# A change to a kernel

A Trainium2 kernel in Tile. Each change is traced through the code before it is run; then its result is given, and at the end why.

## The inputs

From the reference program:

~~~python
D_MODEL = 1024
BATCH = 1
SEQ = 256
DEPTH = 1
DEC_BATCH = 1
DEC_SEQ = 2048
PAST_LEN = 128
EPS = 1e-6
CHUNK = 64
GLA_HEADS = 4
GLA_DK = 32
GLA_DV = 64
GLA_RANK = 16
GLA_GATE_NORM = 16.0
GLA_QK = GLA_HEADS * GLA_DK
GLA_V = GLA_HEADS * GLA_DV
GLA_COLS = 2 * GLA_QK + 2 * GLA_V + 2 * GLA_RANK
RWKV_HEADS = 4
RWKV_HD = 64
RWKV_W = RWKV_HEADS * RWKV_HD
RWKV_W_RANK = 64
RWKV_A_RANK = 64
RWKV_G_RANK = 128
RWKV_LN_EPS = 64e-5
RWKV_COLS = 3 * RWKV_W + 2 * RWKV_W_RANK + 2 * RWKV_A_RANK + RWKV_G_RANK
SSD_HEADS = 8
SSD_HD = 64
SSD_INNER = SSD_HEADS * SSD_HD
SSD_STATE = 128
SSD_GROUPS = 2
SSD_CONV = 5
SSD_CONV_CH = SSD_INNER + 2 * SSD_GROUPS * SSD_STATE
SSD_COLS = SSD_INNER + SSD_CONV_CH + 2 * SSD_HEADS
D_MIX = GLA_V + RWKV_W + SSD_INNER
D_IN = GLA_COLS + RWKV_COLS + SSD_COLS
D_FF = -(-8 * D_MODEL // (3 * 256)) * 256
kernel_name = 'hybrid_gla_rwkv7_ssd_bidir_encoder'
~~~

The reference program's inputs, by name, type and shape:

~~~text
x_prompt: float32 [1, 256, 1024]
x_sample: float32 [1, 2048, 1024]
norm_mix: float32 [1, 1024]
w_in: float32 [1, 1024, 3504]
w_out: float32 [1, 1024, 1024]
gla_a_up: float32 [1, 2, 16, 128]
gla_a_bias: float32 [1, 2, 128]
gla_norm: float32 [1, 64]
rwkv_mu: float32 [1, 1152]
rwkv_w0: float32 [1, 2, 256]
rwkv_w_up: float32 [1, 2, 64, 256]
rwkv_a0: float32 [1, 2, 256]
rwkv_a_up: float32 [1, 2, 64, 256]
rwkv_g_up: float32 [1, 128, 256]
rwkv_k_k: float32 [1, 256]
rwkv_k_a: float32 [1, 256]
rwkv_r_k: float32 [1, 256]
rwkv_ln_g: float32 [1, 256]
rwkv_ln_b: float32 [1, 256]
ssd_conv_w: float32 [1, 5, 1024]
ssd_conv_b: float32 [1, 1024]
ssd_dt_bias: float32 [1, 2, 8]
ssd_A_log: float32 [1, 2, 8]
ssd_D: float32 [1, 8]
ssd_norm: float32 [1, 512]
norm_ffn: float32 [1, 1024]
ffn_gate: float32 [1, 1024, 2816]
ffn_up: float32 [1, 1024, 2816]
ffn_down: float32 [1, 2816, 1024]
final_norm: float32 [1024]
~~~

## The kernel

This version passes the check below. Parts that the changes do not touch are left out, as marked.

~~~python
from contextlib import ExitStack
import numpy as np
import concourse.bass as bass
import concourse.tile as tile
from concourse import mybir
F32 = mybir.dt.float32
# ... lines 7 to 12 stand in the diff
DRAM = bass.MemoryType.DRAM
P = 128
D = 1024
KD = D // P
DFF = 2816
FT = DFF // P
TB = 256
GS = 512
EPS = 1e-6
# ... lines 22 to 25 left out
def constants():
    a = np.arange(128)
    c = np.arange(64)
    ident = np.eye(128, dtype=np.float32)
    le = (a[:, None] <= a[None, :]).astype(np.float32)
    ge = (a[:, None] >= a[None, :]).astype(np.float32)
    gt = (a[:, None] > a[None, :]).astype(np.float32)
    lt = (a[:, None] < a[None, :]).astype(np.float32)
    blk = (a[:, None] // 64 == a[None, :] // 64).astype(np.float32)
    ones = np.ones((128, 128), np.float32)
    j, t = c[:, None], c[None, :]
    no = np.zeros((64, 64), bool)
# ... lines 38 to 64 stand in the diff
CF, CF_AT, CI, CI_AT = constants()
class Encoder:
    def __init__(self, ctx, tc, ins, y_prompt, y_sample):
        self.ctx, self.tc, self.nc, self.ins = ctx, tc, tc.nc, ins
        self.Lp, self.Ls = ins["x_prompt"].shape[1], ins["x_sample"].shape[1]
        self.NT = self.Lp + self.Ls
        self.NB = self.NT // TB
        self.yp, self.ys = y_prompt, y_sample
        self.flip = 0
        pool = lambda n, b, **k: ctx.enter_context(tc.tile_pool(name=n, bufs=b, **k))
        self.cp = pool("const", 1)
# ... lines 76 to 84 stand in the diff
        (eng or self.nc.vector).tensor_tensor(out=out, in0=a, in1=b, op=op)
    def ts(self, out, a, s1, s2=None, op0=ALU.mult, op1=ALU.add, eng=None):
        e = eng or self.nc.vector
        if s2 is None:
            e.tensor_scalar(out=out, in0=a, scalar1=s1, scalar2=None, op0=op0)
        else:
            e.tensor_scalar(out=out, in0=a, scalar1=s1, scalar2=s2, op0=op0, op1=op1)
    def stt(self, out, a, s, b, op0, op1, eng=None):
        (eng or self.nc.vector).scalar_tensor_tensor(out=out, in0=a, scalar=s, in1=b, op0=op0, op1=op1)
    def act(self, out, in_, f, **k):
        self.nc.scalar.activation(out=out, in_=in_, func=f, **k)
    def copy(self, out, in_, eng):
        if eng == "a":
            self.nc.scalar.activation(out=out, in_=in_, func=AF.Copy)
        elif eng == "p":
            self.nc.gpsimd.tensor_copy(out=out, in_=in_)
        else:
            self.nc.vector.tensor_copy(out=out, in_=in_)
    def mm(self, out, lhsT, rhs, start=True, stop=True, tp=None):
        self.nc.tensor.matmul(out, lhsT=lhsT, rhs=rhs, start=start, stop=stop, tile_position=tp)
    SLOT = {"gp": "b9", "av0": "b9", "av1": "b9x", "acc0": "b4a", "acc1": "b4b", "acc2": "b4c", "acc3": "b4d", "gate": "b4e",
# ... lines 106 to 112 stand in the diff
    def m(self, shape, tag, dt=F32, bufs=1):
        if tag in self.SLOT:
            tag, bufs = self.SLOT[tag], 1
        self.uid = getattr(self, "uid", 0) + 1
        return self.mp.tile(shape, dt, tag=tag, name=f"{tag}_{self.uid}", bufs=bufs)
    def ps(self, pool, tag):
        self.uid = getattr(self, "uid", 0) + 1
        return pool.tile([P, 512], F32, tag=tag, name=f"{tag}_{self.uid}")
    def bc(self, ap, axis, n):
        a = ap.unsqueeze(axis)
        s = list(a.shape)
        s[axis] = n
        return a.to_broadcast(s)
    def setup(self):
# ... lines 127 to 151 stand in the diff
        self.ts(self.hmu[:], self.mu[:], 0.5)
        w0 = col("w0", ins["rwkv_w0"][0].rearrange("d (t p) -> p (d t)", p=P), 4)
        a0 = col("a0", ins["rwkv_a0"][0].rearrange("d (t p) -> p (d t)", p=P), 4)
# ... lines 155 to 160 left out
        self.oka = cp.tile([P, 2], F32, name="oka")
        self.ts(self.oka[:], self.ka[:], -1.0, 1.0)
        self.rk = col("rkp", chan("rwkv_r_k"), 2)
# ... lines 164 to 186 stand in the diff
        self.cb = cp.tile([P, 8], F32, name="cbh")
        self.ts(self.cb[:], cb[:], 0.5)
        self.dtb = row("dtb", ins["ssd_dt_bias"][0].rearrange("d h -> (d h)"), 16)
        alog = row("alog", ins["ssd_A_log"][0].rearrange("d h -> (d h)"), 16)
        self.A = cp.tile([P, 16], F32, name="Aneg")
        self.act(self.A[:], alog[:], AF.Exp)
        self.ts(self.A[:], self.A[:], -1.0)
        self.sD = row("sD", ins["ssd_D"][0], 8)
        self.snorm = row("snorm", ins["ssd_norm"][0], 512)
        def const(v, name):
# ... lines 197 to 203 stand in the diff
        nc.vector.memset(self.m64[:, :, 0:1], 0.0)
# ... lines 205 to 222 stand in the diff
        if t < self.Lp:
# ... lines 224 to 230 stand in the diff
            kn = min(4, kt - k0)
            hi = self.wp.tile([P, 4, 256], F32R, tag="wh", name="wh", bufs=3)
            lo = self.wp.tile([P, 4, 256], F32R, tag="wl", name="wl", bufs=3)
            for j in range(0, kn, 2):
                raw = self.wp.tile([P, 2, 256], F32, tag="wr", name="wr", bufs=3)
                o = 0
                for ap, w in srcs:
                    with nc.allow_non_contiguous_dma(reason="column panel"):
# ... lines 239 to 268 stand in the diff
        for k in range(kt):
            for a, b in ((0, 0), (0, 1), (1, 0)):
                self.mm(ps, lhs(k, a), rhs(k, b), start=k == 0 and a + b == 0, stop=k == kt - 1 and a == 1)
    def evac(self, out, in_):
        self.flip += 1
# ... lines 274 to 280 stand in the diff
            self.acc3(ps[:rows, :n], lambda k, a: pan[k][a][:, c0:c0 + rows], lambda k, a: hT[a][:, k, :n], KD)
            ev = self.hp.tile([P, GS], F32, tag="ev", name="ev", bufs=2)
            self.evac(ev[:rows, :n], ps[:rows, :n])
            self.nc.sync.dma_start(out=dram[:rows, idx, t0:t0 + n], in_=ev[:rows, :n])
            c0 += rows
    def tok(self, lhs, pan, i, kt):
        ps = self.ps(self.dps, "d")
# ... lines 288 to 294 stand in the diff
            self.evac(ev[:, :256], ps)
# ... lines 296 to 318 stand in the diff
        o = a0 - (b * TB - h)
        self.nc.sync.dma_start(out=t[:, :, o:o + a1 - a0], in_=dram[:, :n, a0:a1])
# ... lines 321 to 328 left out
        pv = p[:, :, 0:258]
# ... lines 330 to 341 left out
        for dst, up, src, bias in ((sw, self.wup, 6, self.hw0), (sa, self.aup, 7, self.ha0)):
# ... lines 343 to 349 left out
        ps = self.ps(self.sps, "s")
# ... lines 351 to 355 left out
        cs = self.m([P, 16, 64], "b4c")
# ... lines 357 to 362 left out
        kn, sq = self.m([P, 2, 256], "b2a"), self.m([P, 2, 256], "b2b")
# ... lines 364 to 366 left out
        ps = self.ps(self.sps, "s")
# ... lines 368 to 381 left out
        ps = self.ps(self.sps, "s")
# ... lines 383 to 405 left out
        ps = [self.ps(self.sps, "s") for _ in range(2)]
# ... lines 407 to 414 left out
    def rwkv_local(self, q, d):
        nc = self.nc
        AR = q[0][:, 0:1024].rearrange("p (t c n) -> p t c n", t=2, c=4)
# ... lines 418 to 424 stand in the diff
                ps = self.ps(self.sps, "s")
                for cc in range(2):
                    for t in range(2):
# ... lines 428 to 435 stand in the diff
            ps = self.ps(self.sps, "s")
            for c in range(4):
                for t in range(2):
                    o = (2 * c + t) * 64
# ... lines 440 to 466 stand in the diff
        Y = self.ps(self.yps, "y")
        Yv = Y[:].rearrange("p (t n) -> p t n", t=2)
# ... lines 469 to 506 left out
    def gla_a(self, b, S):
        nc = self.nc
        p = self.m([P, 5, 256], "gp")
        t0 = b * TB
        nc.sync.dma_start(out=p[:, 0:2], in_=self.d_gl[:, 0:2, t0:t0 + TB])
# ... lines 512 to 518 stand in the diff
        la, ab = self.m([P, 2, 256], "g2a"), self.m([P, 2, 256], "g2b")
        for d in range(2):
            self.ts(la[:, d], pv[:, d], self.gb[:, d:d + 1], 0.0, ALU.add, ALU.min)
# ... lines 522 to 525 left out
        cs = self.m([P, 4, 128], "g2c")
        for d in range(2):
            self.scan(cs[:, 2 * d:2 * d + 2], self.m128, la[:, d])
        qg = self.m([P, 902], "qg")
# ... lines 530 to 552 left out
        self.tt(kd[:, 1], p[:, 1], xp[:, 1], ALU.mult)
        self.copy(qg[:, 512:768], qd[:, 1], "p")
# ... lines 555 to 561 stand in the diff
                self.tt(qx[d][:], self.bc(qd[:, d, cc], 1, 4), self.bc(self.c["hm"], 2, 128), ALU.mult, nc.gpsimd if d else None)
                self.mm(pp[:], kd[:, d, cc], qx[d][:].rearrange("p h n -> p (h n)"))
# ... lines 564 to 577 stand in the diff
                oh = Ov[64 * e:64 * e + 64, t]
# ... lines 579 to 585 stand in the diff
            self.copy(qg[:, 768 + 64 * c:832 + 64 * c], up[:, 64:128], "a")
            Se = self.m([P, 64], "gSe", bufs=2)
            self.ts(Se[:], S, sc[:, 1, c:c + 1], eng=nc.gpsimd)
# ... lines 589 to 593 left out
    def gla_b(self, b, S):
        nc = self.nc
        qg = self.m([P, 902], "qgb")
        nc.sync.dma_start(out=qg[:], in_=self.q_g[b][:])
        gt = self.m([P, 2, 256], "ggt")
        nc.sync.dma_start(out=gt[:], in_=self.d_gl[:, 2:4, b * TB:b * TB + TB])
        o = qg[:, 0:512].rearrange("p (t n) -> p t n", t=2)
        for c in (1, 0):
# ... lines 602 to 608 stand in the diff
            for h in range(4):
                t, e = h // 2, h % 2
                self.mm(Ov[64 * e:64 * e + 64, t], Sm[:], qx[:, h])
            self.tt(o[:, :, cc], Ov, o[:, :, cc], ALU.add)
            Se = self.m([P, 64], "gSe", bufs=2)
            self.ts(Se[:], S, qg[:, 898 + c:899 + c], eng=nc.gpsimd)
            Sn = self.m([P, 64], "gS", bufs=3)
            self.stt(Sn[:], qg[:, 768 + 64 * c:832 + 64 * c], qg[:, 896 + c:897 + c], Se[:], ALU.mult, ALU.add)
# ... lines 617 to 639 stand in the diff
        self.act(xc, y, AF.Tanh)
# ... lines 641 to 647 stand in the diff
        xr, dt, z, w, pl = sm("s0"), sm("s1"), sm("s2"), sm("s3"), sm("s4")
        self.tt(xr[:], ps[:, 0:32].rearrange("p (c n) -> p c n", c=2), self.bc(self.dtb[:], 1, 2), ALU.add)
# ... lines 650 to 665 left out
        for c in range(2):
            cc = slice(c * P, (c + 1) * P)
            S = self.ssd_chunk(b, c, cc, xc, dt, da, dd, S)
        return S
# ... lines 670 to 686 stand in the diff
        self.mm(ps[:, 16:24], self.c["gt"], f)
        self.mm(ps[:, 24:32], self.c["lt"], r)
        self.mm(ps[:, 32:48], self.c["ones"], da[:, c])
        ex = self.m([P, 48], "sex")
# ... lines 691 to 697 stand in the diff
        self.copy(cb[:].rearrange("p g n -> p (g n)"), cbp[:, 0:256], "a")
# ... lines 699 to 709 stand in the diff
                self.ts(G[:, 4 * g + h], self.c["le"], dd[:, c, 4 * g + h:4 * g + h + 1], dt[:, c, 8 + 4 * g + h:9 + 4 * g + h],
# ... lines 711 to 720 stand in the diff
        self.tt(yv, yo[:].rearrange("p (h n) -> p h n", h=8), self.bc(ex[:, 0:8], 2, 64), ALU.mult)
        self.tt(qs[:, 0:512], yd[:], qs[:, 0:512], ALU.add)
# ... lines 723 to 726 left out
        nc.scalar.dma_start(out=self.q_s[2 * b + c][:, 1040:1296].rearrange("p (g n) -> p g n", g=2), in_=xc[:, 6:8, cc])
        self.copy(qs[:, 1032:1040], ex[:, 40:48], "p")
        Sn = None
# ... lines 730 to 736 stand in the diff
                Sn = self.m([P, 8, 64], "sS", bufs=2)
                self.tt(Sn[:], S, self.bc(ex[:, 32:40], 2, 64), ALU.mult, nc.gpsimd)
                self.tt(Sn[:], up[:].rearrange("p (h n) -> p h n", h=8), Sn[:], ALU.add)
# ... lines 740 to 743 left out
    def ssd_b(self, b, c, S):
        nc = self.nc
        qs = self.m([P, 1040], "qsb")
        nc.sync.dma_start(out=qs[:], in_=self.q_s[2 * b + c][:, 0:1040])
        C = self.m([P, 256], "sC")
# ... lines 749 to 768 stand in the diff
        return tv, Sn[:]
    def zeros(self, shape, tag):
        t = self.m(shape, tag, bufs={"S": 4, "gS": 3, "sS": 2}[tag])
# ... lines 772 to 783 left out
    def pass_b(self, b, st):
        nc = self.nc
        t0 = b * TB
        mix = [self.m([P, KD, TB], f"mix{i}", F32R) for i in range(2)]
# ... lines 788 to 803 left out
        ps = self.ps(self.sps, "s")
# ... lines 805 to 808 left out
        sq = self.m([P, 2, 256], "b2a")
        self.tt(sq[:], y, y, ALU.mult, nc.gpsimd)
        ps = self.ps(self.sps, "s")
        for t in range(2):
            self.mm(ps[:, t * 256:(t + 1) * 256], self.c["blk"], sq[:, t])
        fl = sq[:].rearrange("p t n -> p (t n)")
        self.act(fl, ps[:], AF.Ln, scale=1.0 / 64, bias=self.kgn[:])
        self.act(fl, fl, AF.Exp, scale=-0.5)
# ... lines 817 to 823 left out
        for c in (1, 0):
            tv, st["s"] = self.ssd_b(b, c, st["s"])
            ps = self.ps(self.sps, "s")
# ... lines 827 to 844 stand in the diff
        f0 = 0
        for fn in [2] + [4] * ((FT - 2) // 4):
            av = [self.m([P, 4, GS], f"av{i}", F32R) for i in range(2)]
            for f in range(0, fn, 2):
                cs = slice((f0 + f) * P, (f0 + f + 2) * P)
                gate = self.m([P, 2, GS], "gate")
                for name in ("ffn_gate", "ffn_up"):
                    pan = self.panel([(ins[name][0][:, cs], 256)], KD)
                    for j in range(2):
# ... lines 854 to 870 stand in the diff
            self.stt(acc[i][:], acc[i][:], self.inv_rms(acc[i][:]), g[:], ALU.mult, ALU.mult)
            nc.scalar.dma_start(out=self.xrow(t0 + i * P)[1], in_=acc[i][:])
    def run(self):
        self.setup()
        prompt = [(t, min(GS, self.Lp - t)) for t in range(0, self.Lp, GS)]
        sample = [(t, min(GS, self.NT - t)) for t in range(self.Lp, self.NT, GS)]
        done, st, sb = 0, None, None
        def first(end):
            nonlocal done, st
            while done < self.NB:
                lo, hi = self.seq(done)
                need = (done + 1) * TB
                if need > end or (need == end and need != hi):
                    break
                if done * TB == lo:
                    st = self.states()
                self.pass_a(done, st)
# ... lines 888 to 915 stand in the diff
        "ssd_D", "ssd_norm", "norm_ffn", "ffn_gate", "ffn_up", "ffn_down", "final_norm"]
def build(inputs):
    from concourse import bacc
    nc = bacc.Bacc("TRN2", target_bir_lowering=False, num_devices=1)
    arrays, ins = {}, {}
# ... lines 921 to 923 left out
        ins[name] = nc.dram_tensor(f"in_{name}", a.shape, mybir.dt.from_np(a.dtype), kind="ExternalInput").ap()
# ... lines 925 to 934 left out
~~~

## The check

Each version is built for the chip and then run in the instruction-level simulator with its race detector on. The run must end, and the outputs must be finite and agree with the reference within bounds. A version can fail by a data race, a semaphore race, a deadlock, NaN or inf, wrong values, a read of memory that it has not written, or a refusal by the build. The simulator fills memory that was never written with NaN and refuses most reads of bytes that still belong to an earlier tile. Tile gives a tile its slot at its first write; tiles of one tag take their slots in the order in which the code first writes them, while other ready work may be reordered; a deadlock over slots is found when the kernel is built.

## Change 1, to the kernel above

~~~diff
--- before.py
+++ after.py
@@ -7,6 +7,7 @@
 F32R = mybir.dt.float32r
 BF16 = mybir.dt.bfloat16
 I8 = mybir.dt.int8
+I32 = mybir.dt.int32
 AF = mybir.ActivationFunctionType
 ALU = mybir.AluOpType
 PSUM = bass.MemoryType.PSUM
@@ -38,27 +39,20 @@
     mf = np.block([[no, j <= t], [j < t, j <= t]]).astype(np.float32)
     mb = np.block([[no, j >= t], [j > t, j > t]]).astype(np.float32)
     hm = (a[:, None] // 32 == np.arange(4)[None, :]).astype(np.float32)
-    m2f = np.tile((j + 1 == t) & (t % 2 == 1), (2, 1)).astype(np.float32)
-    m2b = np.tile((t + 1 == j) & (j % 2 == 1), (2, 1)).astype(np.float32)
     i64 = np.tile(np.eye(64, dtype=np.float32), (2, 1))
-    cf = [ident, le, ge, gt, lt, blk, ones, mf, mb, m2f, m2b, i64, hm]
-    names = ["ident", "le", "ge", "gt", "lt", "blk", "ones", "mf", "mb", "m2f", "m2b", "i64", "hm"]
+    cf = [ident, le, ge, gt, lt, blk, ones, mf, mb, i64, hm]
+    names = ["ident", "le", "ge", "gt", "lt", "blk", "ones", "mf", "mb", "i64", "hm"]
     where, off = {}, 0
     for n, x in zip(names, cf):
         where[n] = (off, x.shape[1])
         off += x.shape[1]
     ci, iwhere, ioff = [], {}, 0
-    for b in (2, 4, 8, 16):
+    for b in (1, 2, 4, 8, 16, 32):
         low = (j // (2 * b) == t // (2 * b)) & ((j // b) % 2 == 1) & ((t // b) % 2 == 0)
-        for n, x in ((f"t{b}f", low), (f"t{b}b", low.T)):
+        for n, x in ((f"w{b}f", low.T), (f"w{b}b", low)):
             ci.append(np.tile(x, (2, 1)).astype(np.float32))
             iwhere[n] = (ioff, 64)
             ioff += 64
-    low = (j >= 32) & (t < 32)
-    for n, x in (("w32f", low.T), ("w32b", low)):
-        ci.append(np.tile(x, (2, 1)).astype(np.float32))
-        iwhere[n] = (ioff, 64)
-        ioff += 64
     ci.append(gt.astype(np.float32))
     iwhere["gt"] = (ioff, 128)
     return np.concatenate(cf, 1), where, np.concatenate(ci, 1), iwhere
@@ -76,9 +70,10 @@
         self.wp = pool("weights", 2)
         self.hp = pool("dense", 1)
         self.mp = pool("mix", 1)
-        self.dps = pool("dps", 3, space=PSUM)
+        self.dps = pool("dps", 2, space=PSUM)
         self.sps = pool("sps", 2, space=PSUM)
-        self.cps = pool("cps", 2, space=PSUM)
+        self.aps = pool("aps", 2, space=PSUM)
+        self.cps = pool("cps", 1, space=PSUM)
         self.yps = pool("yps", 1, space=PSUM)
         self.dr = pool("dram", 1, space=DRAM)
     def tt(self, out, a, b, op, eng=None):
@@ -106,7 +101,7 @@
             "sG": "b4a", "srh0": "b4b", "srh1": "b4c", "sE": "b4d", "sxu": "b4e", "sxd": "b2b",
             "g2a": "b4a", "g2b": "b4b", "g2c": "b4c", "g2d": "b4d", "g2a2": "b4a", "g2b2": "b4b", "g2e": "b4e", "g2f": "b2a",
             "gP": "b4c", "gqx0": "b9x", "gqx1": "b4d", "gqxb": "b2b", "gsq": "b2a",
-            "qgb": "qg", "ggt": "gv", "qsb": "qs", "sz": "sxs", "TX": "BK", "N": "b2a", "sBt": "gkt", "sC": "scb"}
+            "qgb": "qg", "ggt": "gv", "qsb": "qs", "sz": "sxs", "X": "BK", "T": "b2a", "N": "qg", "sBt": "gkt", "sC": "scb", "sdr": "scb", "gth": "b2b", "sth": "b2a"}
     def scan(self, out, mask, x):
         self.nc.vector.tensor_tensor_scan(out=out.rearrange("p a b -> p (a b)"), data0=mask[:].rearrange("p a b -> p (a b)"),
                                           data1=x, initial=0.0, op0=ALU.mult, op1=ALU.add)
@@ -127,25 +122,40 @@
         nc, ins, cp = self.nc, self.ins, self.cp
         cf = cp.tile([P, CF.shape[1]], F32, name="cf")
         nc.sync.dma_start(out=cf[:], in_=ins["cf"])
+        self.c = {n: cf[:, o:o + w] for n, (o, w) in CF_AT.items()}
+        self.gain("norm_mix")
+        self.keps = cp.tile([P, 1], F32, name="keps")
+        nc.vector.memset(self.keps[:], EPS)
+        dr = lambda s, n: self.dr.tile(s, F32, name=n, tag=n)
+        self.d_rk = dr([P, 9, self.NT], "d_rk")
+        self.d_xb = dr([P, 8, self.NT], "d_xb")
+        self.d_gl = dr([P, 5, self.NT], "d_gl")
+        self.d_v = dr([self.NT, 256], "d_v")
+        self.d_z = dr([self.NT, 512], "d_z")
+        self.d_x2 = dr([self.NT, D], "d_x2")
+        self.q_r = [dr([P, 2056], f"q_r{b}") for b in range(self.NB)]
+        self.q_v = [dr([64, 1024], f"q_v{b}") for b in range(self.NB)]
+        self.q_o = [dr([P, 1536], f"q_o{b}") for b in range(self.NB)]
+        self.q_g = [dr([P, 902], f"q_g{b}") for b in range(self.NB)]
+        self.q_s = [dr([P, 1296], f"q_s{c}") for c in range(2 * self.NB)]
+    def setup_mixers(self):
+        nc, ins, cp = self.nc, self.ins, self.cp
         ci = cp.tile([P, CI.shape[1]], I8, name="ci")
         cw = self.hp.tile([P, D], F32, tag="x", name="x", bufs=2)
         nc.scalar.dma_start(out=cw[:, :CI.shape[1]], in_=ins["ci"])
         nc.vector.tensor_copy(out=ci[:], in_=cw[:, :CI.shape[1]])
-        self.c = {n: cf[:, o:o + w] for n, (o, w) in CF_AT.items()}
         self.ci = {n: ci[:, o:o + w] for n, (o, w) in CI_AT.items()}
         def col(name, ap, n, scale=None):
             t = cp.tile([P, n], F32, name=name)
             with nc.allow_non_contiguous_dma(reason="parameters by channel"):
-                nc.gpsimd.dma_start(out=t[:], in_=ap)
+                nc.scalar.dma_start(out=t[:], in_=ap)
             return t
         def row(name, ap, n):
             t = cp.tile([P, n], F32, name=name)
-            nc.gpsimd.dma_start(out=t[:], in_=ap.partition_broadcast(P))
+            nc.scalar.dma_start(out=t[:], in_=ap.partition_broadcast(P))
             return t
         chan = lambda n: ins[n][0].rearrange("(t p) -> p t", p=P)
         self.mu = col("mu", chan("rwkv_mu"), 9)
-        self.gmix = col("gmix", chan("norm_mix"), KD)
-        self.gffn = col("gffn", chan("norm_ffn"), KD)
         self.omu = cp.tile([P, 9], F32, name="omu")
         self.ts(self.omu[:], self.mu[:], -1.0, 1.0)
         self.hmu = cp.tile([P, 9], F32, name="hmu")
@@ -164,23 +174,23 @@
         self.lng = col("lng", chan("rwkv_ln_g"), 2)
         self.lnb = col("lnb", chan("rwkv_ln_b"), 2)
         self.wup = cp.tile([P, 256], F32, name="wup")
-        nc.gpsimd.dma_start(out=self.wup[:], in_=ins["rwkv_w_up"][0].rearrange("d r c -> (d r) c"))
+        nc.scalar.dma_start(out=self.wup[:], in_=ins["rwkv_w_up"][0].rearrange("d r c -> (d r) c"))
         self.aup = cp.tile([P, 256], F32, name="aup")
-        nc.gpsimd.dma_start(out=self.aup[:], in_=ins["rwkv_a_up"][0].rearrange("d r c -> (d r) c"))
+        nc.scalar.dma_start(out=self.aup[:], in_=ins["rwkv_a_up"][0].rearrange("d r c -> (d r) c"))
         self.gup = cp.tile([P, 256], F32, name="gup")
-        nc.gpsimd.dma_start(out=self.gup[:], in_=ins["rwkv_g_up"][0])
+        nc.scalar.dma_start(out=self.gup[:], in_=ins["rwkv_g_up"][0])
         self.gla_up = cp.tile([32, 256], F32, name="gla_up")
         nc.vector.memset(self.gla_up[:], 0.0)
         for d in range(2):
-            nc.gpsimd.dma_start(out=self.gla_up[16 * d:16 * d + 16, 128 * d:128 * d + 128], in_=ins["gla_a_up"][0, d])
+            nc.scalar.dma_start(out=self.gla_up[16 * d:16 * d + 16, 128 * d:128 * d + 128], in_=ins["gla_a_up"][0, d])
         self.gb = col("gb", ins["gla_a_bias"][0].rearrange("d c -> c d"), 2)
         self.gnorm = cp.tile([P, 1], F32, name="gnorm")
         for e in range(2):
-            nc.gpsimd.dma_start(out=self.gnorm[64 * e:64 * e + 64, :], in_=ins["gla_norm"][0].rearrange("(p o) -> p o", o=1))
+            nc.scalar.dma_start(out=self.gnorm[64 * e:64 * e + 64, :], in_=ins["gla_norm"][0].rearrange("(p o) -> p o", o=1))
         cw = cp.tile([P, 8, 5], F32, name="cw")
         with nc.allow_non_contiguous_dma(reason="parameters by channel"):
             for k in range(5):
-                nc.gpsimd.dma_start(out=cw[:, :, k], in_=ins["ssd_conv_w"][0, k].rearrange("(t p) -> p t", p=P))
+                nc.scalar.dma_start(out=cw[:, :, k], in_=ins["ssd_conv_w"][0, k].rearrange("(t p) -> p t", p=P))
         self.cw = cp.tile([P, 8, 5], F32, name="cwh")
         self.ts(self.cw[:], cw[:], 0.5)
         cb = col("cb", chan("ssd_conv_b"), 8)
@@ -197,7 +207,7 @@
             t = cp.tile([P, 1], F32, name=name)
             nc.vector.memset(t[:], v)
             return t
-        self.k1, self.keps = const(1.0, "k1"), const(EPS, "keps")
+        self.k1 = const(1.0, "k1")
         self.k12, self.kgn = const(1e-12, "k12"), const(64e-5, "kgn")
         self.m64 = cp.tile([P, 4, 64], F32, name="m64")
         nc.vector.memset(self.m64[:], 1.0)
@@ -205,18 +215,11 @@
         self.m128 = cp.tile([P, 2, 128], F32, name="m128")
         nc.vector.memset(self.m128[:], 1.0)
         nc.vector.memset(self.m128[:, :, 0:1], 0.0)
-        dr = lambda s, n: self.dr.tile(s, F32, name=n, tag=n)
-        self.d_rk = dr([P, 9, self.NT], "d_rk")
-        self.d_xb = dr([P, 8, self.NT], "d_xb")
-        self.d_gl = dr([P, 5, self.NT], "d_gl")
-        self.d_v = dr([self.NT, 256], "d_v")
-        self.d_z = dr([self.NT, 512], "d_z")
-        self.d_x2 = dr([self.NT, D], "d_x2")
-        self.q_r = [dr([P, 2056], f"q_r{b}") for b in range(self.NB)]
-        self.q_v = [dr([64, 1024], f"q_v{b}") for b in range(self.NB)]
-        self.q_o = [dr([P, 1536], f"q_o{b}") for b in range(self.NB)]
-        self.q_g = [dr([P, 902], f"q_g{b}") for b in range(self.NB)]
-        self.q_s = [dr([P, 1296], f"q_s{c}") for c in range(2 * self.NB)]
+    def gain(self, name):
+        if getattr(self, "gained", None) != name:
+            self.gained, self.g = name, self.hp.tile([P, D], F32, tag="gain", name="gain")
+            self.nc.gpsimd.dma_start(out=self.g[:], in_=self.ins[name][0].partition_broadcast(P))
+        return self.g[:]
     def seq(self, b):
         return (0, self.Lp) if b * TB < self.Lp else (self.Lp, self.NT)
     def xrow(self, t):
@@ -224,7 +227,7 @@
             return self.ins["x_prompt"][0, t:t + P, :], self.yp[0, t:t + P, :]
         t -= self.Lp
         return self.ins["x_sample"][0, t:t + P, :], self.ys[0, t:t + P, :]
-    def panel(self, srcs, kt):
+    def panel(self, srcs, kt, pool=0):
         n = sum(w for _, w in srcs)
         nc, out = self.nc, []
         for k0 in range(0, kt, 4):
@@ -239,30 +242,37 @@
                         nc.sync.dma_start(out=raw[:, :, o:o + w], in_=ap[(k0 + j) * P:(k0 + j + 2) * P, :].rearrange("(k p) n -> p k n", p=P))
                     o += w
                 self.copy(hi[:, j:j + 2, :n], raw[:, :, :n], "a")
-                self.tt(lo[:, j:j + 2, :n], raw[:, :, :n], hi[:, j:j + 2, :n], ALU.subtract)
+                self.tt(lo[:, j:j + 2, :n], raw[:, :, :n], hi[:, j:j + 2, :n], ALU.subtract, nc.gpsimd if j == 2 and pool else None)
             out += [(hi[:, k], lo[:, k]) for k in range(kn)]
         return out
     def inv_rms(self, x):
-        junk = self.hp.tile([P, D], BF16, tag="junk", name="junk")
+        junk = self.hp.tile([P, D], BF16, tag="ev", name="junk", bufs=2)
         ss = self.hp.tile([P, 1], F32, tag="ss", name="ss", bufs=4)
         self.act(junk[:], x, AF.Square, accum_out=ss[:])
-        rs = self.hp.tile([P, 1], F32, tag="rs", name="rs", bufs=4)
-        self.act(rs[:], ss[:], AF.Ln, scale=1.0 / D, bias=self.keps[:])
-        self.act(rs[:], rs[:], AF.Exp, scale=-0.5)
-        return rs[:]
+        return self.rsqrt(ss, 1.0 / D)
+    def rsqrt(self, x, scale, tag="rs"):
+        eng = self.nc.gpsimd
+        y, t = [self.hp.tile([P, 1], F32, tag=f"{tag}{i}", name=f"{tag}{i}", bufs=2) for i in range(2)]
+        self.ts(x[:], x[:], scale, EPS, eng=eng)
+        self.ts(y[:].bitcast(I32), x[:].bitcast(I32), -0.5, float(0x5F3759DF), eng=eng)
+        for _ in range(3):
+            self.tt(t[:], y[:], y[:], ALU.mult, eng=eng)
+            self.tt(t[:], t[:], x[:], ALU.mult, eng=eng)
+            self.ts(t[:], t[:], -0.5, 1.5, eng=eng)
+            self.tt(y[:], y[:], t[:], ALU.mult, eng=eng)
+        return y[:]
     def norm_T(self, src, g, hT, i):
         h = self.hp.tile([P, D], F32, tag="x", name="x", bufs=2)
         self.nc.sync.dma_start(out=h[:], in_=src)
-        self.ts(h[:], h[:], self.inv_rms(h[:]))
+        self.stt(h[:], h[:], self.inv_rms(h[:]), g, ALU.mult, ALU.mult)
         cols = slice(i * P, (i + 1) * P)
         for q in range(2):
             ps = self.ps(self.dps, "d")
             for k in range(4):
                 self.nc.tensor.transpose(ps[:, k * P:(k + 1) * P], h[:, (4 * q + k) * P:(4 * q + k + 1) * P], self.c["ident"])
-            for k in range(4):
-                v, c = ps[:, k * P:(k + 1) * P], 4 * q + k
-                self.act(hT[0][:, c, cols], v, AF.Copy, scale=g[:, c:c + 1])
-                self.stt(hT[1][:, c, cols], v, g[:, c:c + 1], hT[0][:, c, cols], ALU.mult, ALU.subtract)
+            v, ks = ps[:].rearrange("p (k n) -> p k n", k=4), slice(4 * q, 4 * q + 4)
+            self.copy(hT[0][:, ks, cols], v, "a")
+            self.tt(hT[1][:, ks, cols], v, hT[0][:, ks, cols], ALU.subtract)
     def new_hT(self, n):
         return [self.hp.tile([P, KD, GS], F32R, tag=f"hT{i}", name=f"hT{i}") for i in range(2)]
     def acc3(self, ps, lhs, rhs, kt):
@@ -274,7 +284,7 @@
         self.copy(out, in_, "a" if self.flip % 2 else "v")
     def in_chan(self, hT, t0, n, cols, dst):
         w = self.ins["w_in"][0]
-        pan = self.panel([(w[:, o:o + c], c) for o, c in cols], KD)
+        pan = self.panel([(w[:, o:o + c], c) for o, c in cols], KD, 1)
         c0 = 0
         for dram, idx, rows in dst:
             ps = self.ps(self.dps, "d")
@@ -288,7 +298,7 @@
         self.acc3(ps[:, :256], lambda k, a: lhs[a][:, k, i * P:(i + 1) * P], lambda k, a: pan[k][a], kt)
         return ps[:, :256]
     def in_tok(self, hT, t0, n, off, dst, d0):
-        pan = self.panel([(self.ins["w_in"][0][:, off:off + 256], 256)], KD)
+        pan = self.panel([(self.ins["w_in"][0][:, off:off + 256], 256)], KD, 1)
         for i in range(n // P):
             ps = self.tok(hT, pan, i, KD)
             ev = self.hp.tile([P, GS], F32, tag="ev", name="ev", bufs=2)
@@ -296,23 +306,31 @@
             self.nc.sync.dma_start(out=dst[t0 + i * P:t0 + (i + 1) * P, d0:d0 + 256], in_=ev[:, :256])
     def normed(self, t0, n, gain, src):
         hT = self.new_hT(n)
-        for i in range(n // P):
-            self.norm_T(src(t0 + i * P), gain, hT, i)
+        with self.tc.high_priority(offset=3000):
+            for i in range(n // P):
+                self.norm_T(src(t0 + i * P), gain, hT, i)
         return hT
     def in_proj(self, t0, n, parts):
-        hT = self.normed(t0, n, self.gmix, lambda t: self.xrow(t)[0])
+        hT = self.normed(t0, n, self.gain("norm_mix"), lambda t: self.xrow(t)[0])
         if 1 in parts:
             for i in range(4):
                 self.in_chan(hT, t0, n, [(R0 + 256 * i, 256)], [(self.d_rk, 2 * i, P), (self.d_rk, 2 * i + 1, P)])
+                yield
             self.in_chan(hT, t0, n, [(R0 + 1024, 128), (G_A, 32), (S_DT, 16)], [(self.d_rk, 8, P), (self.d_gl, 4, 48)])
+            yield
             for i in range(4):
                 self.in_chan(hT, t0, n, [(S_X + 256 * i, 256)], [(self.d_xb, 2 * i, P), (self.d_xb, 2 * i + 1, P)])
+                yield
             self.in_chan(hT, t0, n, [(G_Q, 256)], [(self.d_gl, 0, P), (self.d_gl, 1, P)])
+            yield
             self.in_tok(hT, t0, n, G_V, self.d_v, 0)
+            yield
         if 2 in parts:
             self.in_chan(hT, t0, n, [(G_G, 256)], [(self.d_gl, 2, P), (self.d_gl, 3, P)])
+            yield
             for i in range(2):
                 self.in_tok(hT, t0, n, S_Z + 256 * i, self.d_z, 256 * i)
+                yield
     def load_halo(self, t, dram, n, b, h):
         lo, hi = self.seq(b)
         a0, a1 = max(lo, b * TB - h), min(hi, b * TB + TB + h)
@@ -418,7 +436,10 @@
         BK = q[1][:].rearrange("p (t c n) -> p t c n", t=2, c=4)
         s = "fb"[d]
         SC = self.m([P, 4, 2, 2, 128], "SC")
-        N = self.m([P, 4, 2, 64], "N")
+        N, W = self.m([P, 4, 2, 128], "N"), self.m([P, 4, 2, 64], "W")
+        for e in range(2):
+            nc.gpsimd.memset(N[64 * e:64 * e + 64, :, :, 64 - 64 * e:128 - 64 * e], 0.0)
+        nc.gpsimd.tensor_copy(out=W[:].rearrange("p c t n -> p (c t) n"), in_=self.bc(self.c["i64"], 1, 8))
         msk, mn = self.c["m" + s], self.c["lt" if d == 0 else "gt"]
         for i in range(2):
             for e in range(2):
@@ -428,8 +449,11 @@
                         o = (2 * cc + t) * P
                         self.mm(ps[:, o:o + P], BK[64 * e:64 * e + 64, t, 2 * i + cc], AR[64 * e:64 * e + 64, t, 2 * i + cc])
                 pv = ps[:].rearrange("p (c t n) -> p c t n", c=2, t=2)
-                self.tt(SC[:, 2 * i:2 * i + 2, :, e], pv, self.bc(self.bc(msk, 1, 2), 1, 2), ALU.mult)
-                self.tt(N[64 * e:64 * e + 64, 2 * i:2 * i + 2], pv[0:64, :, :, 0:64], self.bc(self.bc(mn[0:64, 0:64], 1, 2), 1, 2), ALU.mult)
+                b2 = lambda a: self.bc(self.bc(a, 1, 2), 1, 2)
+                h, cs, A = slice(64 * e, 64 * e + 64), slice(2 * i, 2 * i + 2), pv[0:64, :, :, 0:64]
+                nc.vector.copy_predicated(out=W[h, cs], mask=b2(self.ci["w1" + s][h]), data=A)
+                self.tt(N[h, cs, :, h], A, b2(mn[0:64, 0:64]), ALU.mult)
+                self.tt(SC[:, cs, :, e], pv, b2(msk), ALU.mult)
         SC = SC[:].rearrange("p c t e n -> p c (t e) n")
         BKt = self.m([P, 4, 2, 2, 64], "BKt")
         for e in range(2):
@@ -440,27 +464,27 @@
                     nc.tensor.transpose(ps[:, o:o + 64], BK[64 * e:64 * e + 64, t, c], self.c["ident"][64 * e:64 * e + 64, 64 * e:64 * e + 64])
             self.copy(BKt[:, :, :, e], ps[:].rearrange("p (c t n) -> p c t n", c=4, t=2), "av"[e])
         BKt = BKt[:].rearrange("p c t e n -> p c (t e) n")
-        W, TX = self.m([P, 8, 64], "W"), self.m([P, 2, 8, 64], "TX")
-        T, X = TX[:, 0], TX[:, 1]
-        Nu = N[:].rearrange("p c t n -> p (c t) n")
-        self.tt(W[:], Nu, self.bc(self.c["m2" + s], 1, 8), ALU.mult)
-        self.tt(W[:], W[:], self.bc(self.c["i64"], 1, 8), ALU.add)
+        W = W[:].rearrange("p c t n -> p (c t) n")
+        N = N[:].rearrange("p c t n -> p (c t) n")
+        T, X = self.m([P, 8, 64], "T")[:], self.m([P, 8, 128], "X")
+        for e in range(2):
+            nc.gpsimd.memset(X[64 * e:64 * e + 64, :, 64 - 64 * e:128 - 64 * e], 0.0)
         fl = lambda a: a.rearrange("p u n -> p (u n)")
-        nc.vector.transpose(out=fl(T), in_=fl(W[:]))
         def prod(L, R):
             ps = self.ps(self.sps, "s")
             for u in range(8):
                 for e in range(2):
                     h = slice(64 * e, 64 * e + 64)
-                    self.mm(ps[h, u * 64:(u + 1) * 64], L[h, u], R[h, u])
+                    self.mm(ps[h, u * 64:(u + 1) * 64], L[:, u, h], R[:, u])
             return ps[:].rearrange("p (u n) -> p u n", u=8)
-        for bl in (2, 4, 8, 16):
-            self.copy(X, prod(Nu, T), "a")
-            nc.vector.copy_predicated(out=T, mask=self.bc(self.ci[f"t{bl}{s}"], 1, 8), data=prod(W, X))
-            nc.vector.transpose(out=fl(W[:]), in_=fl(T))
-        self.copy(X, prod(Nu, T), "a")
-        nc.vector.copy_predicated(out=W[:], mask=self.bc(self.ci["w32" + s], 1, 8), data=prod(X, W))
-        return AR, SC, BKt, W[:].rearrange("p (c t) n -> p c t n", c=4)
+        for bl in (2, 4, 8, 16, 32):
+            nc.vector.transpose(out=fl(T), in_=fl(W))
+            ps = prod(N, T)
+            for e in range(2):
+                h = slice(64 * e, 64 * e + 64)
+                self.copy(X[h, :, h], ps[h], "av"[e])
+            nc.vector.copy_predicated(out=W, mask=self.bc(self.ci[f"w{bl}{s}"], 1, 8), data=prod(X, W))
+        return AR, SC, BKt, W.rearrange("p (c t) n -> p c t n", c=4)
     def rwkv_chain(self, d, q, UV, loc, S):
         AR, SC, BKt, W = loc
         WT = q[0][:, 1024:1032].rearrange("p (t c) -> p t c", t=2)
@@ -512,7 +536,7 @@
         nc.sync.dma_start(out=p[0:48, 4], in_=self.d_gl[0:48, 4, t0:t0 + TB])
         vt = self.m([P, 2, 256], "gv")
         nc.sync.dma_start(out=vt[:], in_=self.d_v[t0:t0 + TB, :].rearrange("(c p) n -> p c n", p=P))
-        ps = self.ps(self.sps, "s")
+        ps = self.ps(self.aps, "a")
         pv = ps[:].rearrange("p (d n) -> p d n", d=2)
         for d in range(2):
             self.mm(pv[:, d], self.gla_up[:, d * P:(d + 1) * P], p[0:32, 4])
@@ -555,7 +579,7 @@
         og = qg[:, 0:512].rearrange("p (t n) -> p t n", t=2)
         for c in range(2):
             cc = slice(c * P, (c + 1) * P)
-            pf, pb = self.ps(self.sps, "s"), self.ps(self.sps, "s")
+            pf, pb = self.ps(self.aps, "a"), self.ps(self.aps, "a")
             qx = []
             for d, pp in ((0, pf), (1, pb)):
                 qx.append(self.m([P, 4, 128], f"gqx{d}"))
@@ -564,14 +588,14 @@
             Pm = self.m([P, 4, 128], "gP")
             self.copy(Pm[:], pf[:].rearrange("p (h n) -> p h n", h=4), "a")
             nc.vector.copy_predicated(out=Pm[:], mask=self.bc(self.ci["gt"], 1, 4), data=pb[:].rearrange("p (h n) -> p h n", h=4))
-            tp = self.ps(self.sps, "s")
+            tp = self.ps(self.aps, "a")
             for d in range(2):
                 nc.tensor.transpose(tp[:, d * P:(d + 1) * P], kd[:, d, cc], self.c["ident"])
             kt = self.m([P, 2, 128], "gkt")
             self.copy(kt[:], tp[:, 0:256].rearrange("p (d n) -> p d n", d=2), "v")
             Sm = self.m([P, 64], "gSm", bufs=2)
             self.ts(Sm[:], S, sc[:, 0, c:c + 1])
-            O = self.ps(self.sps, "s")
+            O = self.ps(self.aps, "a")
             Ov = O[:, 0:256].rearrange("p (t n) -> p t n", t=2)
             for h in range(4):
                 t, e = h // 2, h % 2
@@ -579,7 +603,7 @@
                 self.mm(oh, Sm[:], qx[0][:, h], stop=False)
                 self.mm(oh, vt[:, c, 64 * h:64 * h + 64], Pm[:, h], start=False)
             self.copy(og[:, :, cc], Ov, "a")
-            up = self.ps(self.sps, "s")
+            up = self.ps(self.aps, "a")
             for d in range(2):
                 for h in range(4):
                     self.mm(up[32 * h:32 * h + 32, d * 64:d * 64 + 64], kt[:, d, 32 * h:32 * h + 32], vt[:, c, 64 * h:64 * h + 64], tp=(0, 32 * h))
@@ -602,7 +626,7 @@
             cc = slice(c * P, (c + 1) * P)
             Sm = self.m([P, 64], "gSm", bufs=2)
             self.ts(Sm[:], S, qg[:, 900 + c:901 + c])
-            O = self.ps(self.sps, "s")
+            O = self.ps(self.aps, "a")
             Ov = O[:, 0:256].rearrange("p (t n) -> p t n", t=2)
             qx = self.m([P, 4, 128], "gqxb")
             self.tt(qx[:], self.bc(qg[:, 512 + c * P:512 + (c + 1) * P], 1, 4), self.bc(self.c["hm"], 2, 128), ALU.mult, nc.gpsimd)
@@ -617,23 +641,25 @@
             S = Sn[:]
         sq = self.m([P, 2, 256], "gsq")
         self.tt(sq[:], o, o, ALU.mult, nc.gpsimd)
-        ps = self.ps(self.sps, "s")
+        ps = self.ps(self.aps, "a")
         for t in range(2):
             self.mm(ps[:, t * 256:(t + 1) * 256], self.c["blk"], sq[:, t])
         fl = sq[:].rearrange("p t n -> p (t n)")
         self.act(fl, ps[:], AF.Ln, scale=1.0 / 64, bias=self.keps[:])
         self.act(fl, fl, AF.Exp, scale=-0.5)
-        self.act(gt[:], gt[:], AF.Silu)
         self.stt(sq[:], sq[:], self.gnorm[:], o, ALU.mult, ALU.mult)
-        self.tt(sq[:], sq[:], gt[:], ALU.mult)
+        th = self.m([P, 2, 256], "gth")
+        self.act(th[:], gt[:], AF.Tanh, scale=0.5)
+        self.stt(gt[:], th[:], 1.0, gt[:], ALU.add, ALU.mult)
+        self.stt(sq[:], gt[:], 0.5, sq[:], ALU.mult, ALU.mult)
         return sq[:], S
     def ssd_a(self, b, S):
         nc = self.nc
-        x = self.m([P, 8, 260], "b9")
+        x = self.m([P, 8, 260], "mix0")
         self.load_halo(x[:], self.d_xb, 8, b, 2)
-        y = self.m([P, 8, 256], "b9x")[:]
+        y = self.m([P, 8, 256], "mix1")[:]
         for i in range(8):
-            self.ts(y[:, i], x[:, i, 0:256], self.cw[:, i, 0:1], self.cb[:, i:i + 1])
+            self.act(y[:, i], x[:, i, 0:256], AF.Identity, scale=self.cw[:, i, 0:1], bias=self.cb[:, i:i + 1])
             for k in range(1, 5):
                 self.stt(y[:, i], x[:, i, k:k + 256], self.cw[:, i, k:k + 1], y[:, i], ALU.mult, ALU.add)
         xc = x[:, :, 0:256]
@@ -641,7 +667,7 @@
         self.stt(xc.opt() if False else xc, xc, 1.0, y, ALU.add, ALU.mult)
         dr = self.m([48, 256], "sdr")
         nc.sync.dma_start(out=dr[32:48, :], in_=self.d_gl[32:48, 4, b * TB:b * TB + TB])
-        ps = self.ps(self.sps, "s")
+        ps = self.ps(self.aps, "a")
         for c in range(2):
             self.mm(ps[:, 16 * c:16 * c + 16], dr[32:48, c * P:(c + 1) * P], self.c["ident"][32:48, 32:48], tp=(32, 0))
         sm = lambda n: self.m([P, 2, 16], n)
@@ -670,17 +696,17 @@
     def ssd_chunk(self, b, c, cc, xc, dt, da, dd, S):
         nc = self.nc
         qs = self.m([P, 1040], "qs")
-        ps = self.ps(self.sps, "s")
+        ps = self.ps(self.aps, "a")
         for i in range(4):
             nc.tensor.transpose(ps[:, i * P:(i + 1) * P], xc[:, i, cc], self.c["ident"])
         xs = self.m([P, 8, 64], "sxs")
         self.copy(xs[:].rearrange("p h n -> p (h n)"), ps[:], "a")
-        ps = self.ps(self.sps, "s")
+        ps = self.ps(self.aps, "a")
         for g in range(2):
             nc.tensor.transpose(ps[:, g * P:(g + 1) * P], xc[:, 4 + g, cc], self.c["ident"])
         Bt = self.m([P, 2, 128], "sBt")
         self.copy(Bt[:].rearrange("p g n -> p (g n)"), ps[:, 0:256], "a")
-        ps = self.ps(self.sps, "s")
+        ps = self.ps(self.aps, "a")
         f, r = da[:, c, 0:8], da[:, c, 8:16]
         self.mm(ps[:, 0:8], self.c["le"], f)
         self.mm(ps[:, 8:16], self.c["ge"], r)
@@ -691,7 +717,7 @@
         self.act(ex[:], ps[:, 0:48], AF.Exp)
         cu = self.m([P, 16], "scu")
         self.tt(cu[:], ex[:, 16:32], dt[:, c], ALU.mult)
-        cbp = self.ps(self.sps, "s")
+        cbp = self.ps(self.aps, "a")
         for g in range(2):
             self.mm(cbp[:, g * P:(g + 1) * P], xc[:, 4 + g, cc], xc[:, 6 + g, cc])
         cb = self.m([P, 2, 128], "scb")
@@ -699,11 +725,18 @@
         G = self.m([P, 8, 128], "sG")
         for g in range(2):
             hs = slice(4 * g, 4 * g + 4)
-            wp = self.ps(self.sps, "s")
+            wp = self.ps(self.aps, "a")
+            sides = []
             for i, (tri, msk, src) in enumerate((("le", "gt", f), ("ge", "lt", r))):
                 rh = self.m([P, 4, 128], f"srh{i}")
                 self.tt(rh[:], self.bc(self.c[tri], 1, 4), self.bc(src[:, hs], 2, 128), ALU.mult, nc.gpsimd if i else None)
-                self.mm(wp[:], self.c[msk], rh[:].rearrange("p h n -> p (h n)"), start=i == 0, stop=i == 1)
+                sides.append((self.c[msk], rh))
+            wv = wp[:].rearrange("p (h n) -> p h n", h=4)
+            for e in range(2):
+                o = slice(64 * e, 64 * e + 64)
+                (ma, ra), (mb, rb) = sides[::-1] if e else sides
+                self.mm(wv[o], ma[:, o], ra[:], stop=False)
+                self.mm(wv[o, :, o], mb[:, o], rb[:, :, o], start=False)
             E = self.m([P, 4, 128], "sE", bufs=2)
             self.act(E[:].rearrange("p h n -> p (h n)"), wp[:], AF.Exp)
             for h in range(4):
@@ -711,10 +744,10 @@
                         ALU.mult, ALU.add)
             self.tt(E[:], E[:], self.bc(cb[:, g], 1, 4), ALU.mult)
             self.tt(G[:, hs], G[:, hs], E[:], ALU.mult)
-        yd = self.ps(self.sps, "s")
+        yd = self.ps(self.aps, "a")
         for h in range(8):
             self.mm(yd[:, h * 64:(h + 1) * 64], G[:, h], xs[:, h])
-        yo = self.ps(self.sps, "s")
+        yo = self.ps(self.aps, "a")
         for g in range(2):
             self.mm(yo[:, g * 256:(g + 1) * 256], xc[:, 6 + g, cc], S[:, 4 * g:4 * g + 4].rearrange("p h n -> p (h n)"))
         yv = qs[:, 0:512].rearrange("p (h n) -> p h n", h=8)
@@ -730,7 +763,7 @@
         for d in range(2):
             xu = self.m([P, 8, 64], "sxu", bufs=2)
             self.tt(xu[:], xs[:], self.bc(cu[:, 8 * d:8 * d + 8], 2, 64), ALU.mult, nc.gpsimd if d else None)
-            up = self.ps(self.sps, "s")
+            up = self.ps(self.aps, "a")
             for g in range(2):
                 self.mm(up[:, g * 256:(g + 1) * 256], Bt[:, g], xu[:, 4 * g:4 * g + 4].rearrange("p h n -> p (h n)"))
             if d == 0:
@@ -749,20 +782,20 @@
         nc.sync.dma_start(out=C[:], in_=self.q_s[2 * b + c][:, 1040:1296])
         z = self.m([P, 512], "sz")
         nc.sync.dma_start(out=z[:], in_=self.d_z[b * TB + c * P:b * TB + (c + 1) * P, :])
-        self.act(z[:], z[:], AF.Silu)
-        yo = self.ps(self.sps, "s")
+        th = self.m([P, 512], "sth")
+        self.act(th[:], z[:], AF.Tanh, scale=0.5)
+        self.stt(z[:], th[:], 1.0, z[:], ALU.add, ALU.mult)
+        yo = self.ps(self.aps, "a")
         for g in range(2):
             self.mm(yo[:, g * 256:(g + 1) * 256], C[:, g * P:(g + 1) * P], S[:, 4 * g:4 * g + 4].rearrange("p h n -> p (h n)"))
         t = self.m([P, 8, 64], "sxd")
         self.tt(t[:], yo[:].rearrange("p (h n) -> p h n", h=8), self.bc(qs[:, 512:520], 2, 64), ALU.mult)
         tv = t[:].rearrange("p h n -> p (h n)")
         self.tt(tv, tv, qs[:, 0:512], ALU.add)
-        self.tt(tv, tv, z[:], ALU.mult)
+        self.stt(tv, tv, 0.5, z[:], ALU.mult, ALU.mult)
         ss = self.m([P, 1], "sss")
         self.act(z[:], tv, AF.Square, accum_out=ss[:])
-        self.act(ss[:], ss[:], AF.Ln, scale=1.0 / 512, bias=self.keps[:])
-        self.act(ss[:], ss[:], AF.Exp, scale=-0.5)
-        self.stt(tv, tv, ss[:], self.snorm[:], ALU.mult, ALU.mult)
+        self.stt(tv, tv, self.rsqrt(ss, 1.0 / 512, "srs"), self.snorm[:], ALU.mult, ALU.mult)
         Sn = self.m([P, 8, 64], "sS", bufs=2)
         self.tt(Sn[:], S, self.bc(qs[:, 1032:1040], 2, 64), ALU.mult, nc.gpsimd)
         self.tt(Sn[:], Sn[:], qs[:, 520:1032].rearrange("p (h n) -> p h n", h=8), ALU.add, nc.gpsimd)
@@ -827,18 +860,21 @@
             for i in range(4):
                 nc.tensor.transpose(ps[:, i * P:(i + 1) * P], tv[:, i * P:(i + 1) * P], self.c["ident"])
             put(4, 4, ps[:].rearrange("p (k n) -> p k n", k=4), slice(c * P, (c + 1) * P))
+        return mix
+    def out_proj(self, b, mix):
+        nc, t0 = self.nc, b * TB
         for c in range(4):
             cs = slice(256 * c, 256 * c + 256)
             pan = self.panel([(self.ins["w_out"][0][:, cs], 256)], KD)
             for i in range(2):
-                x = self.hp.tile([P, 256], F32, tag="xo", name="xo", bufs=1)
+                x = self.hp.tile([P, 256], F32, tag="ev", name="xo", bufs=2)
                 nc.sync.dma_start(out=x[:], in_=self.xrow(t0 + i * P)[0][:, cs])
                 self.tt(x[:], self.tok(mix, pan, i, KD), x[:], ALU.add)
                 nc.scalar.dma_start(out=self.d_x2[t0 + i * P:t0 + (i + 1) * P, cs], in_=x[:])
     def ffn(self, t0, n):
         nc, ins = self.nc, self.ins
         nt = n // P
-        hT = self.normed(t0, n, self.gffn, lambda t: self.d_x2[t:t + P, :])
+        hT = self.normed(t0, n, self.gain("norm_ffn"), lambda t: self.d_x2[t:t + P, :])
         acc = [self.m([P, D], f"acc{i}") for i in range(nt)]
         for i in range(nt):
             nc.sync.dma_start(out=acc[i][:], in_=self.d_x2[t0 + i * P:t0 + (i + 1) * P, :])
@@ -854,17 +890,20 @@
                         ps = self.ps(self.dps, "d")
                         self.acc3(ps[:, :n], lambda k, a: pan[k][a][:, j * P:(j + 1) * P], lambda k, a: hT[a][:, k, :n], KD)
                         if name == "ffn_gate":
-                            self.act(gate[:, j, :n], ps[:, :n], AF.Silu)
+                            self.act(gate[:, j, :n], ps[:, :n], AF.Tanh, scale=0.5)
+                            self.stt(gate[:, j, :n], gate[:, j, :n], 1.0, ps[:, :n], ALU.add, ALU.mult)
                         else:
-                            self.tt(gate[:, j, :n], ps[:, :n], gate[:, j, :n], ALU.mult)
+                            self.stt(gate[:, j, :n], ps[:, :n], 0.5, gate[:, j, :n], ALU.mult, ALU.mult)
                             self.copy(av[0][:, f + j, :n], gate[:, j, :n], "a")
-                            self.tt(av[1][:, f + j, :n], gate[:, j, :n], av[0][:, f + j, :n], ALU.subtract, nc.gpsimd)
+                            self.tt(av[1][:, f + j, :n], gate[:, j, :n], av[0][:, f + j, :n], ALU.subtract)
             for c in range(4):
                 cs = slice(256 * c, 256 * c + 256)
                 pan = self.panel([(ins["ffn_down"][0][f0 * P:(f0 + fn) * P, cs], 256)], fn)
                 for i in range(nt):
                     self.tt(acc[i][:, cs], self.tok(av, pan, i, fn), acc[i][:, cs], ALU.add)
             f0 += fn
+            if f0 < FT:
+                yield
         g = self.hp.tile([P, D], F32, tag="x", name="x", bufs=2)
         nc.gpsimd.dma_start(out=g[:], in_=ins["final_norm"].partition_broadcast(P))
         for i in range(nt):
@@ -888,28 +927,52 @@
                 done += 1
         def second(t0, n):
             nonlocal sb
+            mix = None
             for b in range((t0 + n) // TB - 1, t0 // TB - 1, -1):
                 if (b + 1) * TB == self.seq(b)[1]:
                     sb = self.states()
-                self.pass_b(b, sb)
+                if mix is not None:
+                    self.out_proj(b + 1, mix)
+                mix = self.pass_b(b, sb)
+                yield
+            self.out_proj(t0 // TB, mix)
+        def run(*steps):
+            steps = list(steps)
+            while steps:
+                for s, k in list(steps):
+                    for _ in range(k):
+                        if next(s, steps) is steps:
+                            steps.remove((s, k))
+                            break
+        def emit(steps, k=None):
+            while (k is None or k > 0) and next(steps, steps) is not steps:
+                k = k and k - 1
+        order, now = sample[::-1], 2
         for t0, n in prompt:
-            self.in_proj(t0, n, (1, 2))
+            emit(self.in_proj(t0, n, (1, 2)))
+            if t0 == 0:
+                self.setup_mixers()
             first(t0 + n)
-        for g in reversed(prompt):
-            second(*g)
-        for t0, n in sample:
-            self.in_proj(t0, n, (1,))
-            first(t0 + n)
-        for t0, n in reversed(sample):
-            self.in_proj(t0, n, (2,))
-        order = sample[::-1]
-        second(*order[0])
-        for g in prompt:
-            self.ffn(*g)
-        for k, g in enumerate(order):
-            if k + 1 < len(order):
-                second(*order[k + 1])
-            self.ffn(*g)
+        ahead = [second(*g) for g in reversed(prompt)]
+        for k, (t0, n) in enumerate(sample):
+            dense = self.in_proj(t0, n, (1, 2) if k < now else (1,))
+            if k == 1 or k == len(sample) - 1:
+                for s in ahead:
+                    emit(s, 1)
+                    emit(dense, 5)
+                    emit(s)
+                ahead = []
+                first(t0)
+            emit(dense)
+            if k > 0 or len(sample) == 1:
+                first(t0 + n)
+        for k, (t0, n) in enumerate(order):
+            if len(sample) - 1 - k >= now:
+                emit(self.in_proj(t0, n, (2,)))
+        todo = prompt + order
+        for k, g in enumerate(todo):
+            steps = [(second(*order[k]), 1)] if k < len(order) else []
+            run(*steps, (self.ffn(*g), 2))
 _INS = ["x_prompt", "x_sample", "norm_mix", "w_in", "w_out", "gla_a_up", "gla_a_bias", "gla_norm",
         "rwkv_mu", "rwkv_w0", "rwkv_w_up", "rwkv_a0", "rwkv_a_up", "rwkv_g_up", "rwkv_k_k", "rwkv_k_a",
         "rwkv_r_k", "rwkv_ln_g", "rwkv_ln_b", "ssd_conv_w", "ssd_conv_b", "ssd_dt_bias", "ssd_A_log",
~~~

### Trace

1. The diff in order.
 - Constants: `m2f/m2b` go. CI holds `w1..w32` in f and b plus `gt`.
 - PSUM pools: dps 3→2, new aps 2, cps 2→1; sps 2 and yps 1 stay.
 - SLOT: X→BK, T→b2a, N→qg, sdr→scb, gth→b2b, sth→b2a.
 - setup is split into `setup` and `setup_mixers`; parameter DMAs move to the scalar queue; a `gain` tile is added.
 - panel: some `lo` subtractions go to gpsimd. inv_rms: integer-seeded rsqrt on gpsimd; junk moves to tag `ev`.
 - norm_T: the gain is folded in before the transposes. `normed` gets high priority.
 - in_proj, ffn and second become generators.
 - rwkv_local: block-diagonal N and X, K=128 products, one loop.
 - gla and ssd: PSUM from aps, Silu as Tanh, ssd_a in mix0/mix1, decay matmuls split in halves.
 - run: interleaving.

2. PSUM banks. `ps` makes [P,512] F32, one bank each. After: 2+2+2+1+1 = 8; before: 3+2+2+1 = 8. Eight banks exist, so it fits if each pool has one tag, as the old total of 8 requires.
 Do two `aps` buffers suffice? gla_a holds pf and pb; `tp` then waits for pf's copy to Pm, which needs nothing later. ssd_chunk holds yd and yo together, and `up` comes after both are read. At most two are live.
 cps drops to one buffer. Its users in rwkv_chain are left out, so whether two of them live at once is not visible.

3. CI width and masks. 6·2·64+128 = 896 columns, within the `cw` staging width of 1024. For b=1, `low` is j odd, t even, same pair; `low.T` is t odd, j+1==t, which equals the old `m2f`. `w1b` equals `m2b`. The `gt` offset 768 comes from ioff. Correct.

4. rwkv_local initialisation. Is every byte of N, W and X written? N: e=0 memsets partitions 0–63, columns 64–127; e=1 memsets partitions 64–127, columns 0–63. `N[h, cs, :, h]` fills the diagonal blocks for both i. X has the same layout, with `self.copy(X[h, :, h], ps[h], "av"[e])`. W is fully written by the gpsimd copy of i64 over (c t)=8.
 `copy_predicated(out=W[h, cs], mask=..., data=A)` has an int8 SBUF mask at partition 64e and PSUM data at partition 0. There is one SBUF tensor input, so the Trainium skill's rule on two SBUF inputs in different quadrants (VectorE page) does not apply, and only one input is PSUM. The raw A values equal N's there, since the mask lies in the strict triangle. All bytes are written.

5. The product. `self.mm(ps[h, ...], L[:, u, h], R[:, u])`: K=128, M=64, output at partition 64e. For e=1, columns 64–127 of L are zero in partitions 0–63, so only the matching half contributes. R's other half is finite, because T and W are fully written. `oh` in gla_a already takes a K=128 result at partition 64e.
 Algebra: T=Wᵀ, X=NᵀT, `prod(X, W)`=XᵀW=W N W, written under `w{bl}`. The old loop built (W N W)ᵀ in T under `t{bl}` and transposed it, so the two agree.
 Does the 32×32-block transpose suffice at bl=32? W is then block diagonal with blocks of 32, since bl=16 filled up to 32. First trip bl=2, middle bl=8 and last bl=32 all meet that.

6. Slots in rwkv_local. N (1024 words) now shares qg (902 words); qg tiles belong to gla_a and gla_b, whose uses end inside those functions. X takes BK after the BKt transposes, the last visible read of `BK`, where TX stood before. T takes b2a, which N held across this function earlier. W is now written before SC's loop ends; its former tile, like SC's, is read by the earlier chain, which precedes it in code. No cycle appears.

7. Split decay matmuls. e=0: rows m=0–63 take `gt/le` over all t, then `lt/ge` on columns 0–63. The backward sum needs t<m<64, so columns 64–127 receive zero anyway. e=1 swaps sides; the forward sum needs t>m≥64, so columns 64–127 suffice.
 Are the bits right? The e=1 start matmul clears quadrants 2–3 only, by the Trainium skill's PSUM page, and each start=False write falls on columns its own start matmul set. Columns outside `o` see no stop flag; that page says last_mm has no observable effect on hardware. rh0 and rh1 sit in b4b and b4c, both live legally.

8. rsqrt. `ts(x, x, scale, EPS)` gives ms+eps. The seed is -0.5·bits+0x5F3759DF in fp32 with rounding near 128, negligible against the 3% seed error. Three Newton steps t=1.5-0.5·x·y², y=y·t bring it to fp32 level. All operands are [P,1] in SBUF, legal for gpsimd. The int32 conversion is ordinary fp32 arithmetic, and values stay below 2^31. Pool-to-Pool ordering is Tile's. `y` has two buffers and one consumer each.
 junk: [P,1024] BF16 = 2048 B, the same as ev's 512 F32.

9. norm_T and gain. `stt(h, h, rs, g)` has h and g both in SBUF at partition 0. The hT writes cover 4 panels at once from PSUM; the residual is v-hT[0]. The gain is loaded by `gain` in setup before use; `gain("norm_ffn")` takes the one buffer only after all in_proj calls are emitted. `keps`, `self.c` and the DRAM tiles now stand in setup; ci, gla_up and the rest in setup_mixers, which runs before the first pass_a. hT for in_proj needs none of these.

10. Silu forms. ffn: gate = (tanh(x/2)+1)·x, then 0.5·up·gate. gla: `stt(sq, gt, 0.5, sq)`. ssd_b: `stt(tv, tv, 0.5, z)`. The factor 0.5 appears once in each. th in gla_b uses b2b after qx's matmuls; sq holds b2a. In ssd_b th uses b2a while t takes b2b. In ffn each `stt` on gate has one PSUM operand.

11. ssd_a in mix0/mix1: x is 8·260·4=8320 B against mix's 8192 B, so the slot grows by 128. Could a mix be held when pass_a runs? `emit(s)` finishes the prompt's second, including out_proj, before `first(t0)`. The sample's seconds begin after all `first` calls. No.

12. Interleaving by hand, with illustrative Lp=256 and Ls=2048: groups 256; 768 and so on. k=0: dense with parts (1,2), no first. k=1: pass_b(0), five dense steps, out_proj(0), first(768) runs block 1 only (need 768==end≠2304), rest of dense, first(1280). k=3: first(2304) finishes. Part 2 then covers order[0] and order[1], exactly the groups with index ≥2. Loop: ffn(prompt) with second(s3), ffn(s3) with second(s2), and last ffn(s0) alone. d_x2 of each group is emitted one round earlier.

13. Deadlock over slots in that interleaving? ffn keeps acc0–3 in b4a–b4d and hT across yields. The visible pass_b parts use mix, b2a, b2b, qg, gv, qs, scb, sxs, sS, SC, W, BKt, BK and small tags such as gS, gSm, gSe and sss; none is b4a–b4d. av0/av1 (b9, b9x) and gate (b4e) end before each yield. mix is released by `out_proj(b + 1, mix)` before the next pass_b. Some pass_b lines are left out, so this rests on the printed ones. dps is taken and released inside each step.

14. SBUF space: gain adds 4096 B; junk 2048, xo 1024 and sdr 1024 leave; N adds 488 and CF loses 512. The change is near zero; the total cannot be formed.

15. Weighing. No printed line fails. The riskiest new access is the K=128 product reading the off-diagonal halves of N and X; the memsets `N[64 * e:64 * e + 64, :, :, 64 - 64 * e:128 - 64 * e]` and its X twin close it. What remains is cps with one buffer and the unprinted pass_b tags, where a slot deadlock could arise. The forecast is a pass.

Verdict before the run: it passes the check (chance of passing: 77 in 100).

### Result

The version passed the check.

## Why change 1 passed

A near version was refused by the build:

~~~text
ValueError: I-161: Engine Pool is invalid for TensorScalarPtr instruction. Must be DVE. A scalar_tensor_tensor runs only on the Vector engine (DVE), and the compiler refuses the program. Use nc.vector.scalar_tensor_tensor
  line 266, in norm_T: self.stt(h[:], h[:], self.inv_rms(h[:]), g, ALU.mult, ALU.mult)
  line 252, in inv_rms: return self.rsqrt(ss, 1.0 / D)
  line 259, in rsqrt: self.stt(t[:], y[:], x[:], y[:], ALU.mult, ALU.mult, eng=eng)
  line 88, in stt: (eng or self.nc.vector).scalar_tensor_tensor(out=out, in0=a, scalar=s, in1=b, op0=op0, op1=op1)
~~~

From that version to this one (the hunks that bear on the fault; 3 others are left out):

~~~diff
--- before.py
+++ after.py
@@ -251,11 +251,12 @@
         self.act(junk[:], x, AF.Square, accum_out=ss[:])
         return self.rsqrt(ss, 1.0 / D)
-    def rsqrt(self, x, scale):
+    def rsqrt(self, x, scale, tag="rs"):
         eng = self.nc.gpsimd
-        y, t = [self.hp.tile([P, 1], F32, tag=f"rs{i}", name=f"rs{i}", bufs=4) for i in range(2)]
+        y, t = [self.hp.tile([P, 1], F32, tag=f"{tag}{i}", name=f"{tag}{i}", bufs=2) for i in range(2)]
         self.ts(x[:], x[:], scale, EPS, eng=eng)
         self.ts(y[:].bitcast(I32), x[:].bitcast(I32), -0.5, float(0x5F3759DF), eng=eng)
         for _ in range(3):
-            self.stt(t[:], y[:], x[:], y[:], ALU.mult, ALU.mult, eng=eng)
+            self.tt(t[:], y[:], y[:], ALU.mult, eng=eng)
+            self.tt(t[:], t[:], x[:], ALU.mult, eng=eng)
             self.ts(t[:], t[:], -0.5, 1.5, eng=eng)
             self.tt(y[:], y[:], t[:], ALU.mult, eng=eng)
~~~

The change moves the inverse square root from two ScalarE activations to a chain on `eng = self.nc.gpsimd`, and that is where it could most easily break: every instruction there must be one the Pool engine may run. In the passing version the chain uses only `self.ts` and `self.tt`, that is `tensor_scalar` and `tensor_tensor`, on SBUF tiles of shape [P, 1].

The near version had `self.stt(t[:], y[:], x[:], y[:], ALU.mult, ALU.mult, eng=eng)` in the same loop. The build refused it: "Engine Pool is invalid for TensorScalarPtr instruction. Must be DVE." The lines `self.tt(t[:], y[:], y[:], ALU.mult, eng=eng)` and `self.tt(t[:], t[:], x[:], ALU.mult, eng=eng)` replace it and compute the same x·y². The deciding rule, that a `scalar_tensor_tensor` runs only on the Vector engine, comes from the message.

The other `stt` calls printed in the change pass no `eng`, so `(eng or self.nc.vector)` keeps them on VectorE. The other edits printed in the near diff (tag names, `bufs`) are not tied to the message, and three more hunks are left out; their separate effect is not run.

On a chip. No chip run of this version is shown, and a pass in the simulator leaves that open.

The trace in hindsight. Step 8 met the deciding chain but closed it with "legal for gpsimd" on shape and memory alone; it never asked which instruction types Pool accepts, though the conclusion held. Step 12 holds for its lengths. It leaves out that `first(t0)` with an empty `ahead` also runs at k=3, since `k == len(sample) - 1`; there `first(1792)` does nothing, because block 6 has `need == end` at 1792 while `hi` is 2304. Step 14's 488 (1024-902=122 words) and 512 bytes recount correctly. Steps 2, 6 and 13 rest partly on left-out lines (cps users, chain tags); the pass settles those doubts for the simulator and build only.

To carry over. When arithmetic moves to gpsimd, check the instruction each helper emits, not only operand shapes and memory: here `tensor_scalar` and `tensor_tensor` were accepted on Pool and `scalar_tensor_tensor` was refused.
